# A change to a kernel

A Trainium2 kernel in Tile. Each change is traced through the code before it is run; then its result is given, and at the end why.

## The inputs

From the reference program:

~~~python
D_MODEL = 1024
BATCH = 1
SEQ = 1024
DEPTH = 2
GRID_W = 64
CTX_LEN = 256
EPS = 1e-6
LRU_WIDTH = D_MODEL
LRU_HEADS = 8
LRU_HEAD_DIM = LRU_WIDTH // LRU_HEADS
LRU_C = 8.0
CONV_W = 4
CONV_LEFT = 2
FNET_WIDTH = D_MODEL
FNET_GROUPS = 4
FNET_GROUP_DIM = FNET_WIDTH // FNET_GROUPS
EVEN_IN = 2 * (LRU_WIDTH + FNET_WIDTH)
EVEN_MIX = LRU_WIDTH + FNET_WIDTH
RET_HEADS = 4
RET_QK_DIM = D_MODEL // RET_HEADS
RET_V_DIM = 2 * D_MODEL // RET_HEADS
RET_QK = RET_HEADS * RET_QK_DIM
RET_MIX = RET_HEADS * RET_V_DIM
ODD_IN = 2 * RET_QK + 2 * RET_MIX
CHUNK = 128
ROPE_THETA = 10000.0
ROPE_FREQS = RET_QK_DIM // 4
kernel_name = 'hybrid_rglru_fourier_retention_prefix_trunk'
_drawn_inputs = setup_inputs
def setup_inputs(seed: int = 0):
    key = jax.random.key(seed)
    ks = jax.random.split(key, 21)
    n_even = (DEPTH + 1) // 2
    n_odd = DEPTH // 2
    f32 = jnp.float32
    def nrm(k, shape, scale):
        return scale * jax.random.normal(k, shape, f32)
    u = jax.random.uniform(ks[16], (n_even, 2, LRU_WIDTH), f32, 0.9, 0.999)
    a = u ** (1.0 / LRU_C)
    base_lg = jnp.log1p(-jnp.exp2(-5.0 - jnp.arange(RET_HEADS, dtype=f32)))
    return {
        'x': nrm(ks[0], (BATCH, SEQ, D_MODEL), 1.0),
        'c': nrm(ks[1], (BATCH, D_MODEL), 1.0),
        'ctx': nrm(ks[2], (BATCH, CTX_LEN, D_MODEL), 1.0),
        'c_ctx': nrm(ks[3], (D_MODEL,), 1.0),
        'mod_w': nrm(ks[4], (DEPTH, D_MODEL, 3 * D_MODEL), D_MODEL ** -0.5),
        'mod_b': nrm(ks[5], (DEPTH, 3 * D_MODEL), 0.01),
        'pre_g': 1.0 + nrm(ks[6], (DEPTH, D_MODEL), 0.02),
        'post_g': 1.0 + nrm(ks[7], (DEPTH, D_MODEL), 0.02),
        'mix_w_in': nrm(ks[8], (n_even, D_MODEL, EVEN_IN), D_MODEL ** -0.5),
        'mix_w_out': nrm(ks[9], (n_even, EVEN_MIX, D_MODEL), EVEN_MIX ** -0.5),
        'conv_w': nrm(ks[10], (n_even, CONV_W, LRU_WIDTH), CONV_W ** -0.5),
        'conv_b': nrm(ks[11], (n_even, LRU_WIDTH), 0.01),
        'lru_wa': nrm(ks[12], (n_even, 2, LRU_HEADS, LRU_HEAD_DIM, LRU_HEAD_DIM), LRU_HEAD_DIM ** -0.5),
        'lru_ba': nrm(ks[13], (n_even, 2, LRU_WIDTH), 0.01),
        'lru_wx': nrm(ks[14], (n_even, 2, LRU_HEADS, LRU_HEAD_DIM, LRU_HEAD_DIM), LRU_HEAD_DIM ** -0.5),
        'lru_bx': nrm(ks[15], (n_even, 2, LRU_WIDTH), 0.01),
        'lru_lam': jnp.log(a) - jnp.log1p(-a),
        'fnet_w': nrm(ks[17], (n_even, FNET_GROUPS, FNET_GROUP_DIM, FNET_GROUP_DIM), FNET_GROUP_DIM ** -0.5),
        'ret_w_in': nrm(ks[18], (n_odd, D_MODEL, ODD_IN), D_MODEL ** -0.5),
        'ret_w_out': nrm(ks[19], (n_odd, RET_MIX, D_MODEL), RET_MIX ** -0.5),
        'ret_log_gamma': base_lg * jnp.exp(nrm(ks[20], (n_odd, 2, RET_HEADS), 0.05)),
    }
def setup_inputs(seed=0):
    import zlib
    import numpy as np
    out = dict(_drawn_inputs(seed))
    spreads = {}
    factors = {'post_g': 2.754, 'conv_b': 4.414, 'lru_ba': 30.412, 'lru_bx': 8.0}
    for name, (base, spread) in spreads.items():
        noise = np.random.default_rng([zlib.crc32(name.encode()), seed]).standard_normal(out[name].shape)
        drawn = base * np.exp(spread * noise) if base else spread * noise
        out[name] = jnp.asarray(drawn.astype(out[name].dtype))
    for name, factor in factors.items():
        out[name] = (out[name] * factor).astype(out[name].dtype)
    return out
~~~

## The kernel

This version passes the check below. Parts that the changes do not touch are left out, as marked.

~~~python
from contextlib import ExitStack
import numpy as np
import concourse.bass as bass
import concourse.tile as tile
from concourse import mybir
F32 = mybir.dt.float32
F32R = mybir.dt.float32r
AF = mybir.ActivationFunctionType
ALU = mybir.AluOpType
AX = mybir.AxisListType
PSUM = bass.MemoryType.PSUM
DRAM = bass.MemoryType.DRAM
P = 128
D = 1024
T = 1024
TC = 256
NT = T + TC
KT = D // P
EPS = 1e-6
H = 4
NCH = T // P
OW0, OW1, OWE, OWF = [120, 140, 120, 150]
SBB = 9
FJ = 6
MP = 2
MH = 3
GT = "aux"
WE = ['vg', 'vg']
FI = 2
POPS = [2, 2, 2, 2, 2, 3, 3, 8]
WB = 3
OWS, OWR = [150, 250]
BW1 = 3
SQ = 0
LAG = 3
BW, BS, BV, BF, BT = [2, 4, 1, 6, 3]
WRB = 3
XI = 4
CHUNKS = [(256, 512), (768, 512), (0, 256)]
def build(nc, tc, I, out, dbg=None):
    ctx = ExitStack()
    with ctx:
        _build(ctx, nc, tc, I, out, dbg or {})
def _build(ctx, nc, tc, I, out, dbg):
    def mm(o, a, b, start, stop):
        nc.tensor.matmul(o, lhsT=a, rhs=b, start=start, stop=stop)
    def low(o, x, h, eng=None):
        hh = h.bitcast(F32)
        if eng is nc.gpsimd:
            nc.gpsimd.tensor_tensor(out=o, in0=x, in1=hh, op=ALU.subtract)
        else:
            nc.vector.tensor_tensor(out=o, in0=x, in1=hh, op=ALU.subtract)
    def split(x, h, l, he="a", le="v"):
        if he == "a":
            nc.scalar.copy(h, x)
        else:
            nc.vector.tensor_copy(h, x)
        low(l, x, h, nc.gpsimd if le == "g" else None)
    def acc3(o, ah, al, bh, bl, start, stop):
        mm(o, ah, bh, start, False)
        mm(o, ah, bl, False, False)
        mm(o, al, bh, False, stop)
    def pool(name, bufs=1, side=None, space=None):
        kw = dict(name=name, bufs=bufs)
        if side:
            kw["side"] = side
        if space:
            kw["space"] = space
        if space is not DRAM:
            kw["reuse_waits"] = "tile"
        return tc.alloc_tile_pool(**kw)
    dram = pool("dram", space=DRAM)
    ya_d = dram.tile([KT, P, NT], F32, name="ya_d")
    yb_d = dram.tile([KT, P, NT], F32, name="yb_d")
    x1_d = dram.tile([KT, P, T], F32, name="x1_d")
    qs_d = dram.tile([H, P, NCH, 640], F32, name="qs_d")
    k_d = dram.tile([H, 10, P, 256], F32, name="k_d")
    v_d = dram.tile([H, 10, P, 512], F32, name="v_d")
    g_d = dram.tile([H, P, NCH, 4, P], F32, name="g_d")
    cp = pool("const")
    ones = cp.tile([P, P], F32, name="ones")
    nc.vector.memset(ones, 1.0)
    eps_t = cp.tile([P, 1], F32, name="eps_t")
    nc.vector.memset(eps_t, EPS)
    ident = cp.tile([P, P], F32, name="ident")
    sel = cp.tile([P, 2], F32, name="sel")
    nc.gpsimd.dma_start(sel, I["sel"])
    modb = cp.tile([P, 2, 24], F32, name="modb")
    nc.gpsimd.dma_start(modb, I["modb"])
    gcol = cp.tile([P, 2, 2, 8], F32, name="gcol")
    nc.gpsimd.dma_start(gcol, I["gcol"])
    convw = cp.tile([P, 5, 8], F32, name="convw")
    lrub = cp.tile([P, 3, 2, 8], F32, name="lrub")
    cc = cp.tile([P, 8, 2], F32, name="cc")
    nc.sync.dma_start(cc, I["cc"])
    s32 = cp.tile([P, 8, 32], F32, name="s32")
    nc.vector.memset(s32, 0.0)
    gs = cp.tile([P, 2, 8, 2], F32, name="gs")
    sh = cp.tile([P, 2, 8, 2], F32, name="sh")
    gp = cp.tile([P, 2, 8, 2], F32, name="gp")
    sc1 = cp.tile([P, 2, 8], F32, name="sc1")
    nc.vector.tensor_scalar(out=sc1, in0=modb[:, :, 8:16], scalar1=1.0, scalar2=None, op0=ALU.add)
    sp8 = cp.tile([P, 2, 8], F32, name="sp8")
    sn8 = cp.tile([P, 2, 8], F32, name="sn8")
    def softplus():
        t = [lp.tile([P, 2, 8], F32, name=f"spt{i}") for i in range(5)]
# ... lines 107 to 123 left out
    def mod_flush():
        while late:
            late.pop(0)()
    def mod_cols(l, parts, f, pl=None):
        a = ps.tile([P, 512], F32, tag="aux", name="mod_a", bufs=4)
        def rows(o, w):
            for k in range(8):
                j = k % 4
                nc.tensor.matmul(o[32 * j:32 * j + 32], lhsT=s32[:, k, :], rhs=w[:, k, :],
                                 start=(k < 4), stop=(k >= 4), tile_position=(0, 32 * j))
        if pl:
            raw = pl.tile([P, 8, 2 * P], F32, tag="modw", name="modw", bufs=3)
            nc.sync.dma_start(raw, I["modw0"][f])
            rows(a[:, 0:2 * P], raw)
        else:
            for i, part in enumerate(parts):
                raw = wp.tile([P, 8, P], F32, tag="wr", name="modw", bufs=WRB)
# ... lines 141 to 143 left out
        r = wp.tile([P, 2 * P], F32, tag="modr", name="modr", bufs=1)
        nc.vector.tensor_copy(r[:, :n * P], a[:, :n * P])
        def columns():
            c = ps.tile([P, 512], F32, tag="aux", name="mod_c", bufs=4)
# ... lines 148 to 159 left out
    def rstd_into(r, ss):
        nc.scalar.activation(r, ss, AF.Sqrt, bias=eps_t, scale=1.0 / D)
        nc.vector.reciprocal(r, r)
    def rstd_cols(ss, cn, res, dg):
        n = cn // P
        o = ps.tile([P, 512], F32, tag="aux", name="ssb", bufs=4)
# ... lines 166 to 168 left out
        r = cp.tile([P, 4], F32, tag="rcol", name="rcol", bufs=2)
# ... lines 170 to 173 left out
        b = ps.tile([P, 512], F32, tag="aux", name="rbc", bufs=4)
# ... lines 175 to 178 left out
    def xtile(k):
        return [xtile1(k, ci) for ci in range(3)]
    def xtile1(k, ci):
        c0, cn = CHUNKS[ci]
        if c0 == 0:
            t = xp.tile([P, 2, cn], F32R, tag=f"xc{k}", name=f"xc{k}")
            return [t[:, i, :] for i in range(2)]
        return [xp.tile([P, cn], F32R, tag=f"x{p}{k}{c0}", name=f"x{p}{k}") for p in "hl"]
    wp = pool("w0", side="right")
    ps = pool("ps0", space=PSUM)
    def wtile(src, off=0, le="g"):
        raw = wp.tile([P, 8, P], F32, tag="wr", name="wr", bufs=WRB)
        wh = wp.tile([P, 8, P], F32R, tag="wh", name="wh", bufs=2)
        wl = wp.tile([P, 8, P], F32R, tag="wl", name="wl", bufs=2)
        if off:
            with tc.high_priority(offset=off):
                nc.sync.dma_start(raw, src)
                split(raw, wh, wl, le=le)
        else:
            nc.sync.dma_start(raw, src)
            split(raw, wh, wl, le=le)
        return wh, wl
    sp = pool("start")
    hx = [xtile(f) for f in range(KT)]
    xr = [sp.tile([P, NT], F32, tag=f"xr{f}", name=f"xr{f}") for f in range(KT)]
    rs = sp.tile([P, NT], F32, name="rs")
    def load_x(ci):
        c0, cn = CHUNKS[ci]
        for f in range(KT):
            nc.sync.dma_start(xr[f][:, c0:c0 + cn], I["cT"][:, f, :] if c0 == 0 else I["xT"][:, f, c0 - TC:c0 - TC + cn])
    def stats(ci):
        c0, cn = CHUNKS[ci]
        o = ps.tile([P, 512], F32, tag="aux", name="ss", bufs=4)
        for f in range(KT):
            sq = sp.tile([P, 512], F32, tag="sq", name="sq", bufs=4)
            nc.scalar.activation(sq[:, :cn], xr[f][:, c0:c0 + cn], AF.Square)
            mm(o[:, :cn], ones, sq[:, :cn], f == 0, f == KT - 1)
        rstd_into(rs[:, c0:c0 + cn], o[:, :cn])
    def normed(f, ci):
        c0, cn = CHUNKS[ci]
        x = xr[f][:, c0:c0 + cn]
        nc.vector.tensor_tensor(out=x, in0=x, in1=rs[:, c0:c0 + cn], op=ALU.mult)
    def make_h(f, ci):
        c0, cn = CHUNKS[ci]
        s = slice(c0, c0 + cn)
        hh, hl = hx[f][ci]
        j = 1 if c0 == 0 else 0
        x = xr[f][:, s]
        nc.scalar.activation(x, x, AF.Identity, bias=sh[:, 0, f, j:j + 1], scale=gs[:, 0, f, j:j + 1])
        split(x, hh, hl, he="a" if ci == 0 else "v", le="v" if ci == 1 else "g")
# ... lines 229 to 239 left out
    pre = [(0, ci, ps.tile([P, 512], F32, tag="mm", name="pj", bufs=4)) for ci in range(3)]
    pre.append((1, 0, ps.tile([P, 512], F32, tag="mm", name="pj", bufs=4)))
# ... lines 242 to 256 left out
    def first_tile(t):
        wh, wl = w2[t]
        for ci, (c0, cn) in enumerate(CHUNKS):
            o = [o for a, b, o in pre if (a, b) == (t, ci)]
            if o:
                o = o[0]
            else:
                o = ps.tile([P, 512], F32, tag="mm", name="pj", bufs=4)
                for k in range(KT):
                    acc3(o[:, :cn], wh[:, k, :], wl[:, k, :], *hx[k][ci], k == 0, k == KT - 1)
            yield c0, cn, o
    def gemm(wh, wl, xs, chunks, name, kouter=False, tag="mm"):
        os_ = [ps.tile([P, 512], F32, tag="mm", name=name, bufs=4) for _ in chunks] if kouter else None
# ... lines 270 to 273 left out
        for i, ci in enumerate(chunks):
# ... lines 275 to 277 left out
            else:
                o = ps.tile([P, 512], F32, tag=tag, name=name, bufs=4)
# ... lines 280 to 282 left out
    def proj0(n, off, kouter=False, tag="mm"):
        if n in (0, 16):
            yield from first_tile(n // 16)
            return
        wh, wl = wtile(I["win"][n], off)
        yield from gemm(wh, wl, hx, range(3), "pj", kouter, tag)
# ... lines 289 to 292 left out
    NZ = NT + 2
    ZCH = [(258, 512), (770, 512), (0, 256)]
    tab = [None]
    def intab(ins):
        if tab[0] is not None:
            tc.add_manual_dep(ins.ins, tab[0].ins.name, mybir.DependencyInfo(mybir.DependencyClass.NoSync, mybir.DependencyReason.DATA),
                              reason="table order")
        tab[0] = ins
    fz = pool("four_z")
    def channel_mats(g):
        cd = wp.tile([P, 2, 2, P], F32, tag="wr", name="cd", bufs=WRB)
        nc.sync.dma_start(cd, I["cd"])
        fw = fz.tile([P, 2, 256], F32, tag="fw", name="fw")
        nc.sync.dma_start(fw, I["fw"][g])
        pc = ps.tile([P, 2, 256], F32, tag="aux", name="cwp", bufs=4)
# ... lines 308 to 310 left out
        f_ = fz.tile([P, 2, 256], F32, tag="cwf", name="cwf")
        h_ = fz.tile([P, 2, 256], F32R, tag="cwh", name="cwh")
        l_ = fz.tile([P, 2, 256], F32R, tag="cwl", name="cwl")
# ... lines 314 to 316 left out
    def four_z(n):
        z = fz.tile([P, NT + 2], F32, tag="z", name="z", bufs=2)
        nc.gpsimd.memset(z[:, T:T + 1], 0.0)
        nc.gpsimd.memset(z[:, NT + 1:NT + 2], 0.0)
        for c0, cn, o in proj0(n, OW0):
            d0 = T + 1 if c0 == 0 else c0 - TC
            nc.scalar.copy(z[:, d0:d0 + cn], o[:, :cn])
        return z
    nc.sync.dma_start(convw, I["convw"])
    def gate_a(n):
        sga = lq.tile([P, NT], F32, tag="sga", name="sga", bufs=2)
        for c0, cn, o in proj0(16 + n, OW1, tag=GT):
            s = sga[:, c0:c0 + cn]
            intab(nc.scalar.activation(s, o[:, :cn], AF.Sigmoid))
            nc.vector.tensor_tensor(out=s, in0=o[:, :cn], in1=s, op=ALU.mult)
        return sga
    rest = [(0, (2,), f) for f in range(KT)] + [(1, p, f) for p in ((0, 1), (2,)) for f in range(KT)]
    def mod_next():
        mod_flush()
        mod_cols(*rest.pop(0))
    def lru_in(n):
        xa = lp.tile([P, NZ + 4], F32, tag="xa", name="xa", bufs=1)
# ... lines 339 to 344 left out
        gr = lp.tile([P, 4, P], F32, tag="gr", name="gr", bufs=1)
        gh = lp.tile([P, 4, P], F32R, tag="gh", name="gh", bufs=1)
        gl = lp.tile([P, 4, P], F32R, tag="gl", name="gl", bufs=1)
        nc.sync.dma_start(gr, I["lruw"][n])
        return xa, (gr, gh, gl)
    def lru_conv(n, xa):
        z = lp.tile([P, NZ], F32, tag="z", name="zl", bufs=1)
# ... lines 352 to 359 left out
        zh = lp.tile([P, NZ], F32R, tag="zh", name="zlh", bufs=1)
        zl = lp.tile([P, NZ], F32R, tag="zl", name="zll", bufs=1)
        split(z, zh, zl, he="v")
# ... lines 363 to 366 left out
    for n in range(8):
# ... lines 368 to 370 left out
        split(gr, gh, gl, he="v")
# ... lines 372 to 376 left out
        r = [lq.tile([P, NT], F32, tag=f"r{d}", name=f"r{d}", bufs=1) for d in range(2)]
        b = [lq.tile([P, NT], F32, tag=f"b{d}", name=f"b{d}", bufs=1) for d in range(2)]
        t = [lq.tile([P, NT], F32, tag=f"t{d}", name=f"t{d}", bufs=1) for d in range(2)]
        for d in range(2):
            for gi, dst in ((0, r[d]), (1, b[d])):
                for (z0, cn), (c0, _) in zip(ZCH, CHUNKS):
                    o = ps.tile([P, 512], F32, tag="aux", name="pg", bufs=4)
# ... lines 384 to 392 left out
        for d in range(2):
            intab(nc.scalar.activation(r[d], r[d], AF.Exp, scale=sn8[:, d, n:n + 1]))
            a2 = lp.tile([P, NZ + 4], F32, tag="xa", name="a2", bufs=1)[:, :NT]
# ... lines 396 to 415 left out
    def stage(cn):
        return stg.tile([P, 512], F32, tag="st", name="st", bufs=10)[:, :cn]
    def load_raw(src, chunks):
        for k in range(KT):
# ... lines 420 to 430 left out
            yield raw
    def load_y(raws, xs, le="v"):
        for k, raw in enumerate(raws):
            for ci in raw:
                xs[k][ci] = xtile1(k, ci)
                split(raw[ci], *xs[k][ci], he="v" if ci == 2 else "a", le="v" if ci == 2 else le)
            yield
    fc = pool("fconst")
    cts = fc.tile([P, 260], F32, name="cts")
    nc.scalar.dma_start(cts, I["dftx"])
    dh = fc.tile([P, 2, 1028], F32R, name="dh")
    dl = fc.tile([P, 2, 1028], F32R, name="dl")
    COSE, COSO, SINE, SINO = (0, 258), (258, 256), (514, 256), (770, 258)
    fp = pool("four_out")
    fq = pool("four_in")
    def gate_b(n, kouter=False):
        if n < 7:
            sgb = fp.tile([P, NT], F32, tag="sgb", name="sgb", bufs=1)
        else:
            sgb = fz.tile([P, NT + 2], F32, tag="z", name="sgb", bufs=2)[:, :NT]
        for c0, cn, o in proj0(24 + n, OW0, kouter):
            intab(nc.scalar.activation(sgb[:, c0:c0 + cn], o[:, :cn], AF.Silu))
        return sgb
    def dft_tables():
        for j in range(2):
            for b in range(2):
                s = slice(b * 514, (b + 1) * 514)
                dr = wp.tile([P, 514], F32, tag="wr", name="dr", bufs=WRB)
                nc.sync.dma_start(dr, I["dftc"][:, j, s])
                split(dr, dh[:, j, s], dl[:, j, s], he="v", le="g")
    for g in range(4):
        cf, ch, cl = channel_mats(g) if g else cw0
        zz = []
        for ct in range(2):
# ... lines 465 to 468 left out
            s2 = fq.tile([P, 2], F32, tag=f"zsp{ct}", name="zsp", bufs=1)
# ... lines 470 to 472 left out
            for e, op in ((0, ALU.add), (1, ALU.subtract)):
                w = fq.tile([P, 512], F32, tag=f"ze{e}{ct}", name=f"ze{e}", bufs=1)
                wc = fq.tile([P, P], F32, tag=f"zc{e}{ct}", name=f"zc{e}", bufs=1)
# ... lines 476 to 481 left out
        zx = [fq.tile([1, 512], F32R, tag=f"zx{p}", name=f"zx{p}") for p in "hl"]
        split(zz[0][1][0:1, :], *zx)
        zcx, zsx = zz[0][2][0:1, :], zz[0][0][0:1, :]
        for i, (a, b) in enumerate(zip(*zz)):
            if i == 0:
                zs = fq.tile([P, 2], F32, tag="zss", name="zss")
# ... lines 488 to 493 left out
        for e in range(2):
            zh = fq.tile([P, 512], F32R, tag=f"zh{e}", name=f"zh{e}")
            zl = fq.tile([P, 512], F32R, tag=f"zl{e}", name=f"zl{e}")
# ... lines 497 to 511 left out
        A = {}
        Ac = []
        for e in range(2):
            wc, zh, zl = zf[e]
            for par in range(2):
                pa = ps.tile([P, 2, 256], F32, tag="aux", name="pa", bufs=4)
# ... lines 518 to 522 left out
                ah = fp.tile([P, 2, 256], F32R, tag=f"ah{e}{par}", name="ah")
                al = fp.tile([P, 2, 256], F32R, tag=f"al{e}{par}", name="al")
# ... lines 525 to 527 left out
            pa = ps.tile([P, 2, 256], F32, tag="aux", name="pac", bufs=4)
# ... lines 529 to 531 left out
            a = fp.tile([P, 256], F32, tag=f"ac{e}", name="ac")
            nc.scalar.copy(a, pa[:, 0, :])
            Ac.append(a)
        for ct in range(2):
            cs = slice(ct * P, (ct + 1) * P)
            pn = ps.tile([P, 512], F32, tag="aux", name="pn", bufs=4)
            mm(pn[:, 0:2], cf[:, 0, cs], zs, True, False)
            mm(pn[:, 0:2], cf[0:1, 1, cs], zsx, False, True)
            nb = fp.tile([P, 4], F32, tag="nb", name="nb", bufs=2)
# ... lines 541 to 545 left out
            def dftmm(e, par, blk):
                next(side, None)
                o = ps.tile([P, 512], F32, tag="aux", name="pd", bufs=4)
                b0, bn = blk
                ah, al = A[e, par]
                for j in range(2):
                    acc3(o[:, :bn], ah[:, j, cs], al[:, j, cs], dh[:, j, b0:b0 + bn], dl[:, j, b0:b0 + bn], j == 0, j == 1)
                return o
            pe = dftmm(0, 0, COSE)
            po = dftmm(0, 1, COSO)
            spe = fp.tile([P, 258], F32, tag="spe", name="spe")
            nc.scalar.activation(spe[:, 0:258:2], pe[:, 0:258:2], AF.Identity, bias=nb[:, 0:1], scale=1.0)
            nc.scalar.activation(spe[:, 1:258:2], pe[:, 1:258:2], AF.Identity, bias=nb[:, 2:3], scale=1.0)
            u = fp.tile([P, 256], F32, tag="u", name="u")
# ... lines 560 to 564 left out
            sqe = fp.tile([P, 256], F32, tag="sqe", name="sqe")
            nc.scalar.copy(sqe, qe[:, 0:256])
            v = fp.tile([P, 256], F32, tag="v", name="v")
# ... lines 568 to 570 left out
            y = fp.tile([P, NT], F32, tag="y", name="y", bufs=1)
            L = TC
# ... lines 573 to 578 left out
            pcx = ps.tile([P, 2, 130], F32, tag="aux", name="pcx", bufs=4)
            for e in range(2):
                mm(pcx[:, e, :], Ac[e][:, cs], cts[:, e * 130:(e + 1) * 130], True, True)
            spc = fp.tile([P, 256], F32, tag="u", name="spc")
# ... lines 583 to 598 left out
    def w1tile(src, off, le="g"):
        i = turn[0] % 4
        turn[0] += 1
        raw = (wb if i // 2 else wa).tile([P, 4, 256], F32, tag="wr", name="wr1", bufs=2)
        if i == 3:
            wh, wl = [wb.tile([P, 4, 256], F32R, tag=n, name="w1") for n in ("sx", "sy")]
        else:
            wh, wl = [(wb if i // 2 else wa).tile([P, 4, 256], F32R, tag=n, name="w1", bufs=2 - i // 2) for n in ("wh", "wl")]
        with tc.high_priority(offset=off):
            nc.sync.dma_start(raw, src)
            split(raw, wh, wl, le=le)
        return wh, wl
# ... lines 611 to 613 left out
    acc = [[(al if c0 else ac).tile([P, cn], F32, tag=f"acc{f}{c0}", name=f"acc{f}") for c0, cn in CHUNKS] for f in range(KT)]
    cidx = {c0: ci for ci, (c0, _) in enumerate(CHUNKS)}
    def outproj0(f, half, xs, chunks, kouter=False):
        wh, wl = w1tile(I["wout0"][f, half], OWE, WE[half][f % 2])
        wh, wl = [w.rearrange("p k (j m) -> p (k j) m", j=2) for w in (wh, wl)]
        yield from gemm(wh, wl, xs, chunks, "po", kouter)
    ssum = ep.tile([P, NT], F32, name="ssum")
    mskE = stage(512).rearrange("p (a n) -> p a n", n=P)
    nc.sync.dma_start(mskE, I["mskE"])
    lg = lc.tile([P, 8], F32, name="lg")
    nc.sync.dma_start(lg, I["lg"].partition_broadcast(P))
    kx = lc.tile([P, 6], F32, name="kx")
# ... lines 626 to 628 left out
    qd = lc.tile([P, H, 2, P], F32, name="qd")
    kd = lc.tile([P, H, 6], F32, name="kd")
    cdec = lc.tile([P, 8], F32, name="cdec")
    msk = stg.tile([P, H, P], F32, name="msk")
# ... lines 633 to 645 left out
    nc.scalar.activation(cdec, lg, AF.Exp, scale=128.0)
    nc.vector.tensor_scalar(out=kd, in0=kd, scalar1=1.0 / 16, scalar2=None, op0=ALU.mult)
    def first_half(chunks):
        for f in range(KT):
            for c0, cn, o in outproj0(f, 0, yx, chunks, f == KT - 1):
                nc.scalar.copy(acc[f][cidx[c0]], o[:, :cn])
            yield
    def second_half(chunks):
        for f in range(KT):
            for c0, cn, o in outproj0(f, 1, yx, chunks):
# ... lines 656 to 660 left out
                else:
                    sq = ep.tile([P, 512], F32, tag="sq", name="sq", bufs=2)[:, :cn]
# ... lines 663 to 667 left out
    def load_xi(f, ci, t):
        c0, cn = CHUNKS[ci]
        nc.sync.dma_start(t, I["cT"][:, f, :] if c0 == 0 else I["xT"][:, f, c0 - TC:c0 - TC + cn])
        return t
    def boundary(ci):
# ... lines 673 to 681 left out
        for f in range(KT):
# ... lines 683 to 694 left out
            else:
                sq = ep.tile([P, 512], F32, tag="sq", name="sq2", bufs=2)[:, :cn]
# ... lines 697 to 703 left out
        def h1(f):
            a = acc[f][ci]
            nc.vector.tensor_tensor(out=a, in0=a, in1=r2, op=ALU.mult)
            nc.scalar.activation(a, a, AF.Identity, bias=sh[:, 1, f, j:j + 1], scale=gs[:, 1, f, j:j + 1])
            return a
# ... lines 709 to 729 left out
    def steps(gen, n):
        for _ in range(n):
            if next(gen, 0) == 0:
                return
    def both(*gens):
        gens = list(gens)
        while gens:
            for g in list(gens):
                if next(g, 0) == 0:
                    gens.remove(g)
                else:
                    yield
# ... lines 742 to 752 left out
    def rest_of(got, raws):
        yield from got
        yield from raws
# ... lines 756 to 777 left out
        def __init__(self, i, off):
            self.t = [w1tile(I["w1"][i, :, 4 * a:4 * a + 4, :], off, "vg"[a]) for a in range(2)]
        def __call__(self, part, k, c):
            return self.t[k // 4][part][:, k % 4, c]
    ALLC = slice(0, 256)
    def tok_group(w, j, name):
        o = ps.tile([P, 512], F32, tag="aux", name=name, bufs=4)
        for k in range(KT):
            x = [t[:, j * P:(j + 1) * P] for t in hx[k][2]]
            acc3(o[:, 0:256], *x, w(0, k, ALLC), w(1, k, ALLC), k == 0, k == KT - 1)
        return o[:, 0:256]
    def ctx_out(w, j, dst):
        o = tok_group(w, j, "pkc")
        t = stage(256)
        nc.scalar.copy(t, o)
        nc.sync.dma_start(dst, t)
    for h in range(H):
        for i in range(3):
            w = Pair(h * 6 + 1 + i, OWF)
            for j in range(2):
                ctx_out(w, j, v_d[h, j, :, (i - 1) * 256:i * 256] if i else k_d[h, j])
# ... lines 799 to 803 left out
    over = tx.tile([P, 512], F32R, name="spare")
    def again(f, ci):
        return al.tile([P, 512], F32R, tag=f"acc{f}{CHUNKS[ci][0]}", name=f"t{f}")
    for k in range(4):
        t4, (t3, t2) = acc[k + 4][0], [acc[f][1] for f in (k, k + 4)]
        for n, t, le in (("t2", t2, "vg"[k % 2]), ("t3", t3, "v"), ("t4", t4, "v")):
            if n == "t2":
                p = [xp.tile([P, 512], F32R, tag=f"xc{i}", name=f"xt{i}") for i in (k, k + 4)]
# ... lines 812 to 820 left out
    rope = rp.tile([P, 2, T], F32, name="rope")
    nc.sync.dma_start(rope, I["rope"])
    def load_qk(h, c):
        x = stage(512)
        nc.sync.dma_start(x, qs_d[h, :, c, 0:512])
        return x
    def chunk_k(h, c, x):
        o = ps.tile([P, 384], F32, tag="aux", name="pkt", bufs=4)
        for m in range(2):
            mm(o[:, 256:384], x[:, m * P:(m + 1) * P], x[:, 256 + m * P:256 + (m + 1) * P], m == 0, m == 1)
        for m in range(2):
            nc.tensor.transpose(o[:, m * P:(m + 1) * P], x[:, m * P:(m + 1) * P], ident)
        t = stage(384)
        nc.scalar.copy(t[:, 0:256], o[:, 0:256])
        nc.sync.dma_start(k_d[h, 2 + c], t[:, 0:256])
        nc.vector.tensor_tensor(out=t[:, 256:384], in0=o[:, 256:384], in1=msk[:, h, :], op=ALU.mult)
        nc.sync.dma_start(qs_d[h, :, c, 512:640], t[:, 256:384])
    def rope_out(h, col, hf, a, b):
        cs, sn = rope[:, 0, hf * 512:(hf + 1) * 512], rope[:, 1, hf * 512:(hf + 1) * 512]
        tm = [stage(512) for i in range(4)]
        for i, (x, y) in enumerate(((a, cs), (b, sn), (b, cs), (a, sn))):
            nc.vector.tensor_tensor(out=tm[i], in0=x, in1=y, op=ALU.mult)
        for m, op in ((0, ALU.subtract), (1, ALU.add)):
            t = tm[2 * m]
            nc.gpsimd.tensor_tensor(out=t, in0=t, in1=tm[2 * m + 1], op=op)
            nc.sync.dma_start(qs_d[h, :, hf * 4:(hf + 1) * 4, col + m * P:col + (m + 1) * P], t.rearrange("p (c n) -> p c n", n=P))
    def qk_out(h, half, hf, x):
        rope_out(h, 256 - 256 * half, hf, *x)
    def v_out(h, half, hf, x):
        for i in range(2):
            j = 2 + 4 * hf + 2 * i
            nc.sync.dma_start(v_d[h, j:j + 2, :, half * 256:(half + 1) * 256].rearrange("j p c -> p j c"),
                              x[i].rearrange("p (j c) -> p j c", j=2))
    def g_out(h, half, hf, x):
        for m in range(2):
            t = x[m]
            nc.scalar.activation(t, t, AF.Silu)
            nc.sync.dma_start(g_d[h, :, hf * 4:(hf + 1) * 4, 2 * half + m, :], t.rearrange("p (c n) -> p c n", n=P))
    def unit(i, tokens_out, emit, h, side):
        A = {}
        with tc.high_priority(offset=OWR):
            for j, (n, ct, kh) in enumerate((("a", 0, 0), ("c", 1, 0), ("d", 1, 1), ("b", 0, 1))):
                A[n] = (wb if j // 2 else wa).tile([P, 4, 256], F32, tag="wr", name="wr3", bufs=2)
                nc.sync.dma_start(A[n], I["w1"][i + ct, :, 4 * kh:4 * kh + 4, :])
            A["s1"], A["s2"] = [wb.tile([P, 4, 256], F32R, tag=n, name="wr3").bitcast(F32) for n in ("sx", "sy")]
# ... lines 866 to 869 left out
        def product(n, hn):
            with tc.high_priority(offset=OWS):
# ... lines 872 to 876 left out
                wh, wl = [(wb if q else wa).tile([P, 4, 256], F32R, tag=n, name="w3", bufs=2 - q) for n in ("wh", "wl")]
# ... lines 878 to 880 left out
            os_ = [ps.tile([P, 512], F32, tag=tag, name="pst", bufs=4) for _ in range(2)]
# ... lines 882 to 892 left out
        def add(p, q, o=None):
            r = o or [stage(512) for _ in range(2)]
            for i in range(2):
                nc.vector.tensor_tensor(out=r[i], in0=p[i], in1=q[i], op=ALU.add)
            return r
        def tmp(n):
            return [w3_.tile([P, 512], F32, tag=f"{n}{i}", name=n) for i in range(2)]
        X = product("a", "a")
# ... lines 901 to 903 left out
        C = add(s1, product("b", "c"))
        emit(h, 0, 0, C)
        Z = product("s1", "t1")
# ... lines 907 to 912 left out
    def chunks_k(h):
        yield
        x = load_qk(h, 0)
        yield
        for c in range(NCH):
            nx = load_qk(h, c + 1) if c < NCH - 1 else None
            chunk_k(h, c, x)
            x = nx
            yield
# ... lines 922 to 937 left out
    gk_ = pool("retk")
    gp_ = pool("retb")
    ga_ = pool("reta")
    hacc = [ga_.tile([P, T], F32, tag=f"ha{f}", name=f"ha{f}") for f in range(KT)]
    fss = {t: ga_.tile([P, n], F32, tag=f"fss{t}", name=f"fss{t}") for t, n in ((0, 512), (512, 256), (768, 256))}
    def load_kv(h, j):
        kr = gk_.tile([P, 256], F32, tag="kr", name="kr", bufs=3)
        vr = gk_.tile([P, 512], F32, tag="vr", name="vr", bufs=3)
        nc.sync.dma_start(kr, k_d[h, j])
        nc.sync.dma_start(vr, v_d[h, j])
        vh = gk_.tile([P, 512], F32R, tag="vh", name="vh", bufs=3)
        vl = gk_.tile([P, 512], F32R, tag="vl", name="vl", bufs=3)
        split(vr, vh, vl, le="g")
        return kr, vh, vl
    def kdec(kr, col):
        kh = gk_.tile([P, 256], F32R, tag="kh", name="kh", bufs=3)
        kl = gk_.tile([P, 256], F32R, tag="kl", name="kl", bufs=3)
        nc.scalar.activation(kh, kr, AF.Copy, scale=col)
        nc.vector.scalar_tensor_tensor(out=kl, in0=kr, scalar=col, in1=kh.bitcast(F32), op0=ALU.mult, op1=ALU.subtract)
        return kh, kl
    def dstate(ks, vs, m, o, start, stop):
        acc3(o, ks[0][:, m * P:(m + 1) * P], ks[1][:, m * P:(m + 1) * P], vs[0], vs[1], start, stop)
    def final(t0, n):
        c = 512 // n
        xi = {}
        def load(f):
            t = gp_.tile([P, c, n], F32R, tag="wl" if c > 1 and f == 6 else "wh", name="fxi", bufs=WB).bitcast(F32)
            nc.sync.dma_start(t, x1_d[f:f + c, :, t0:t0 + n].rearrange("k p t -> p k t"))
            for i in range(c):
                xi[f + i] = t[:, i, :]
        for f in range(0, min(4 * c, KT), c):
            if f < 3 * c or c > 1:
                load(f)
        res = []
        dg = gp_.tile([P, 512], F32R, tag="wl", name="dg", bufs=WB).bitcast(F32)[:, :n]
        st = rstd_cols([fss[t0][:, :n]], n, res, dg)
        def rows(f):
            for i in range(f, f + 2):
                t = hacc[i][:, t0:t0 + n]
                nc.vector.scalar_tensor_tensor(out=t, in0=t, scalar=gp[:, 1, i, 0:1], in1=res[0], op0=ALU.mult, op1=ALU.mult)
                (nc.vector if i % 3 == 2 and t0 else nc.gpsimd).tensor_tensor(out=t, in0=t, in1=xi[i], op=ALU.add)
                nc.sync.dma_start(out[:, i, t0:t0 + n], t)
                if c == 1 and i + 3 < KT:
                    load(i + 3)
        return [lambda: next(st), lambda: next(st)] + [lambda f=f: rows(f) for f in range(0, KT, 2)]
    kept = {}
    def outproj1(h, t0, n, ys, f):
        if f in kept:
            wh, wl = kept[f]
        else:
            raw = gp_.tile([P, 4, P], F32, tag="wr", name="wr2", bufs=WB)
            if h < H - 1:
                wh = gp_.tile([P, 4, P], F32R, tag="wh", name="wh2", bufs=WB)
                wl = gp_.tile([P, 4, P], F32R, tag="wl", name="wl2", bufs=WB)
            else:
                w = gp_.tile([P, 2, 512], F32R, tag="sb", name="wk", bufs=SBB)
# ... lines 994 to 996 left out
        o = ps.tile([P, 512], F32, tag="mm", name="ph", bufs=4)[:, :n]
# ... lines 998 to 1000 left out
        dst = hacc[f][:, t0:t0 + n]
# ... lines 1002 to 1005 left out
        if h == H - 1:
            ss = fss[t0][:, :n]
            if f == 0:
                nc.scalar.activation(ss, dst, AF.Square)
            else:
                sq = gp_.tile([P, 512], F32R, tag="wl", name="fsq", bufs=WB).bitcast(F32)[:, :n]
# ... lines 1012 to 1025 left out
    def left_states(h):
        st = {"sb": [None] * NCH}
        kv = [load_kv(h, j) for j in range(2)]
        st["sf"] = gp_.tile([P, 2, 512], F32, tag="sf", name="sf", bufs=3)
        st["sb"][7] = gp_.tile([P, 2, 512], F32, tag="sb", name="sb", bufs=SBB)
        for d, dst in ((1, st["sb"][7]), (0, st["sf"])):
            ks = [kdec(kv[j][0], kd[:, h, 2 + 2 * d + j:3 + 2 * d + j]) for j in range(2)]
            for m in range(2):
                o = ps.tile([P, 512], F32, tag="aux", name="pds", bufs=4)
                for j in range(2):
                    dstate(ks[j], kv[j][1:], m, o, j == 0, j == 1)
                nc.scalar.copy(dst[:, m, :], o)
        yield st
        for c in range(7, 0, -1):
            kr, vh, vl = load_kv(h, 2 + c)
            kb = kdec(kr, kd[:, h, 1:2])
            sb = st["sb"]
            sb[c - 1] = gp_.tile([P, 2, 512], F32, tag="sb", name="sb", bufs=SBB)
            for m in range(2):
                o = ps.tile([P, 512], F32, tag="aux", name="pds", bufs=4)
                dstate(kb, (vh, vl), m, o, True, True)
                nc.vector.scalar_tensor_tensor(out=sb[c - 1][:, m, :], in0=sb[c][:, m, :], scalar=cdec[:, H + h:H + h + 1], in1=o,
                                               op0=ALU.mult, op1=ALU.add)
            yield None
    def fwd_chunk(h, st, c):
        sf, sb = st["sf"], st["sb"]
        qr = gp_.tile([P, 384], F32, tag="qr", name="qr", bufs=2)
        nc.sync.dma_start(qr, qs_d[h, :, c, 256:640])
        gt = gp_.tile([P, 4, P], F32, tag="gt", name="gt2", bufs=2)
        nc.sync.dma_start(gt, g_d[h, :, c])
        kr, vh, vl = load_kv(h, 2 + c)
        ops = []
        sch = gp_.tile([P, P], F32R, tag="sch", name="sch", bufs=2)
        scl = gp_.tile([P, P], F32R, tag="scl", name="scl", bufs=2)
        split(qr[:, 256:384], sch, scl)
        o = ps.tile([P, 512], F32, tag="mm", name="po", bufs=4)
        acc3(o, sch, scl, vh, vl, True, False)
        for d, sd in ((0, sf), (1, sb[c])):
            q = gp_.tile([P, 2, P], F32, tag="qf", name="qf", bufs=2)
            qh = gp_.tile([P, 2, P], F32R, tag="qh", name="qh", bufs=2)
            ql = gp_.tile([P, 2, P], F32R, tag="ql", name="ql", bufs=2)
            for m in range(2):
                nc.vector.tensor_tensor(out=q[:, m, :], in0=qr[:, m * P:(m + 1) * P], in1=qd[:, h, d, :], op=ALU.mult)
            split(q, qh, ql)
            for m in range(2):
                sth = ga_.tile([P, 512], F32R, tag=f"sh{d}{m}", name="sth", bufs=1)
                stl = ga_.tile([P, 512], F32R, tag=f"sl{d}{m}", name="stl", bufs=1)
                split(sd[:, m, :], sth, stl, le="g" if d else "v")
                acc3(o, qh[:, m, :], ql[:, m, :], sth, stl, False, d == 1 and m == 1)
        if "o" in dbg:
            od = gp_.tile([P, 512], F32, tag="od", name="od", bufs=1)
            nc.vector.tensor_copy(od, o)
            nc.sync.dma_start(dbg["o"][h, c], od)
        if c < 7:
            kf = kdec(kr, kd[:, h, 0:1])
            sf2 = gp_.tile([P, 2, 512], F32, tag="sf", name="sf", bufs=3)
            for m in range(2):
                po = ps.tile([P, 512], F32, tag="aux", name="pds", bufs=4)
                dstate(kf, (vh, vl), m, po, True, True)
                nc.vector.scalar_tensor_tensor(out=sf2[:, m, :], in0=sf[:, m, :], scalar=cdec[:, h:h + 1], in1=po,
                                               op0=ALU.mult, op1=ALU.add)
            st["sf"] = sf2
        st6 = gp_.tile([P, 6], F32, tag="st6", name="st6", bufs=3)
        mv = gp_.tile([P, 4], F32, tag="mv", name="mv", bufs=3)
        nc.vector.bn_stats(st6, o)
        nc.vector.bn_aggr(mv[:, 0:2], st6)
        nc.scalar.activation(mv[:, 2:3], mv[:, 1:2], AF.Sqrt, bias=eps_t, scale=1.0)
        nc.vector.reciprocal(mv[:, 2:3], mv[:, 2:3])
        nc.vector.scalar_tensor_tensor(out=mv[:, 3:4], in0=mv[:, 0:1], scalar=-1.0, in1=mv[:, 2:3], op0=ALU.mult, op1=ALU.mult)
        hn = gp_.tile([P, 512], F32, tag="hn", name="hn", bufs=2)
        nc.scalar.activation(hn, o, AF.Identity, bias=mv[:, 3:4], scale=mv[:, 2:3])
        yield
        pt = ps.tile([P, 4, P], F32, tag="aux", name="pt", bufs=4)
        for m in range(4):
            nc.tensor.transpose(pt[:, m, :], hn[:, m * P:(m + 1) * P], ident)
        yf = gp_.tile([P, 4, P], F32, tag="yf", name="yf", bufs=1)
        nc.vector.tensor_tensor(out=yf, in0=pt, in1=gt, op=ALU.mult)
        if c % 4 == 0:
            st["ys"] = (ga_.tile([P, 4, 512], F32R, tag="yh", name="yh", bufs=2), ga_.tile([P, 4, 512], F32R, tag="yl", name="yl", bufs=2))
        cs = slice((c % 4) * P, (c % 4 + 1) * P)
        ys = st["ys"]
        split(yf, ys[0][:, :, cs], ys[1][:, :, cs], le="g")
    todo = []
    nxt = left_states(0)
    st = next(nxt)
    for _ in nxt:
        pass
    def finish(h, c, st, gen):
        next(gen, None)
        parts = []
        if c % 4 == 3 and (c == 3 or h < H - 1):
            parts = [(c // 4 * 512, 512)]
        elif h == H - 1 and c in (5, 7):
            parts = [((c - 1) * P, 256)]
        for t0, n in parts:
            todo.extend([lambda f=f, h=h, t0=t0, n=n, ys=st["ys"]: outproj1(h, t0, n, ys, f) for f in range(KT)])
    def pop(n):
        for _ in range(n):
            if todo:
                todo.pop(0)()
# ... lines 1126 to 1140 left out
        st = st2
# ... lines 1142 to 1151 left out
def _consts():
# ... lines 1153 to 1163 left out
    def tw(s, n, fn):
        a = (s[..., None] * np.arange(n)) % T
        return (fn(2 * np.pi * a / T) / 32).astype(f32)
# ... lines 1167 to 1176 left out
    col = np.tile(np.arange(64, dtype=f32), 16)
# ... lines 1178 to 1187 left out
    col = lambda v: v.reshape(*v.shape[:-1], -1, P)
# ... lines 1189 to 1197 left out
    cols = np.arange(4 * D)
# ... lines 1199 to 1215 left out
def kernel(**inputs):
# ... lines 1217 to 1219 left out
    arrays, I = {}, {}
    given = _layout(**{k: np.asarray(v) for k, v in inputs.items()})
    given.update(_consts())
    for name, v in given.items():
        v = np.ascontiguousarray(v)
        arrays[f"in_{name}"] = v
        I[name] = nc.dram_tensor(f"in_{name}", v.shape, mybir.dt.from_np(v.dtype), kind="ExternalInput").ap()
    out = nc.dram_tensor("out", (P, KT, T), F32, kind="ExternalOutput").ap()
# ... lines 1228 to 1233 left out
~~~

## The check

Each version is built for the chip and then run in the instruction-level simulator with its race detector on. The run must end, and the outputs must be finite and agree with the reference within bounds. A version can fail by a data race, a semaphore race, a deadlock, NaN or inf, wrong values, a read of memory that it has not written, or a refusal by the build. The simulator fills memory that was never written with NaN and refuses most reads of bytes that still belong to an earlier tile. Tile gives a tile its slot at its first write; tiles of one tag take their slots in the order in which the code first writes them, while other ready work may be reordered; a deadlock over slots is found when the kernel is built.

## Change 1, to the kernel above

~~~diff
--- before.py
+++ after.py
@@ -35,6 +35,8 @@
 LAG = 3
 BW, BS, BV, BF, BT = [2, 4, 1, 6, 3]
 WRB = 3
+KB = 3
+VB = 9
 XI = 4
 CHUNKS = [(256, 512), (768, 512), (0, 256)]
 def build(nc, tc, I, out, dbg=None):
@@ -73,9 +75,10 @@
     ya_d = dram.tile([KT, P, NT], F32, name="ya_d")
     yb_d = dram.tile([KT, P, NT], F32, name="yb_d")
     x1_d = dram.tile([KT, P, T], F32, name="x1_d")
-    qs_d = dram.tile([H, P, NCH, 640], F32, name="qs_d")
-    k_d = dram.tile([H, 10, P, 256], F32, name="k_d")
-    v_d = dram.tile([H, 10, P, 512], F32, name="v_d")
+    qk_d = dram.tile([H, P, NCH, 512], F32, name="qk_d")
+    qs_d = dram.tile([H, NCH, P, 1280], F32, name="qs_d")
+    k_d = dram.tile([H, 10, 2, P, 512], F32, name="k_d")
+    v_d = dram.tile([H, 10, P, 2, 512], F32, name="v_d")
     g_d = dram.tile([H, P, NCH, 4, P], F32, name="g_d")
     cp = pool("const")
     ones = cp.tile([P, P], F32, name="ones")
@@ -786,16 +789,29 @@
             x = [t[:, j * P:(j + 1) * P] for t in hx[k][2]]
             acc3(o[:, 0:256], *x, w(0, k, ALLC), w(1, k, ALLC), k == 0, k == KT - 1)
         return o[:, 0:256]
-    def ctx_out(w, j, dst):
+    def k_parts(h, j, o, cols):
+        for d, i in enumerate(cols):
+            t = stage(512).bitcast(F32R)
+            col = kd[:, h, i:i + 1]
+            nc.scalar.activation(t[:, 0:256], o, AF.Copy, scale=col)
+            nc.vector.scalar_tensor_tensor(out=t[:, 256:512], in0=o, scalar=col, in1=t[:, 0:256].bitcast(F32),
+                                           op0=ALU.mult, op1=ALU.subtract)
+            nc.sync.dma_start(k_d[h, j, d], t.bitcast(F32))
+    def v_parts(h, j, half, o):
+        t = stage(512).bitcast(F32R)
+        split(o, t[:, 0:256], t[:, 256:512])
+        nc.sync.dma_start(v_d[h, j, :, :, half * 256:(half + 1) * 256], t.bitcast(F32).rearrange("p (a c) -> p a c", a=2))
+    def ctx_out(w, h, j, i):
         o = tok_group(w, j, "pkc")
-        t = stage(256)
-        nc.scalar.copy(t, o)
-        nc.sync.dma_start(dst, t)
+        if i:
+            v_parts(h, j, i - 1, o)
+        else:
+            k_parts(h, j, o, (2 + j, 4 + j))
     for h in range(H):
         for i in range(3):
             w = Pair(h * 6 + 1 + i, OWF)
             for j in range(2):
-                ctx_out(w, j, v_d[h, j, :, (i - 1) * 256:i * 256] if i else k_d[h, j])
+                ctx_out(w, h, j, i)
                 steps(bd, BV)
     steps(bd, 99)
     ac.release()
@@ -822,7 +838,7 @@
     nc.sync.dma_start(rope, I["rope"])
     def load_qk(h, c):
         x = stage(512)
-        nc.sync.dma_start(x, qs_d[h, :, c, 0:512])
+        nc.sync.dma_start(x, qk_d[h, :, c])
         return x
     def chunk_k(h, c, x):
         o = ps.tile([P, 384], F32, tag="aux", name="pkt", bufs=4)
@@ -830,11 +846,19 @@
             mm(o[:, 256:384], x[:, m * P:(m + 1) * P], x[:, 256 + m * P:256 + (m + 1) * P], m == 0, m == 1)
         for m in range(2):
             nc.tensor.transpose(o[:, m * P:(m + 1) * P], x[:, m * P:(m + 1) * P], ident)
-        t = stage(384)
-        nc.scalar.copy(t[:, 0:256], o[:, 0:256])
-        nc.sync.dma_start(k_d[h, 2 + c], t[:, 0:256])
-        nc.vector.tensor_tensor(out=t[:, 256:384], in0=o[:, 256:384], in1=msk[:, h, :], op=ALU.mult)
-        nc.sync.dma_start(qs_d[h, :, c, 512:640], t[:, 256:384])
+        k_parts(h, 2 + c, o[:, 0:256], (0, 1))
+        t = stage(256).bitcast(F32R)
+        f = t[:, P:2 * P]
+        nc.vector.tensor_tensor(out=f.bitcast(F32), in0=o[:, 256:384], in1=msk[:, h, :], op=ALU.mult)
+        split(f.bitcast(F32), t[:, 0:P], f)
+        nc.sync.dma_start(qs_d[h, c, :, 1024:1280], t.bitcast(F32))
+        for d in range(2):
+            t = stage(512).bitcast(F32R)
+            f = t[:, 256:512]
+            nc.vector.tensor_tensor(out=f.bitcast(F32).rearrange("p (m n) -> p m n", m=2), in0=x[:, 256:512].rearrange("p (m n) -> p m n", m=2),
+                                    in1=qd[:, h, d:d + 1, :].to_broadcast([P, 2, P]), op=ALU.mult)
+            split(f.bitcast(F32), t[:, 0:256], f)
+            nc.sync.dma_start(qs_d[h, c, :, 512 * d:512 * (d + 1)], t.bitcast(F32))
     def rope_out(h, col, hf, a, b):
         cs, sn = rope[:, 0, hf * 512:(hf + 1) * 512], rope[:, 1, hf * 512:(hf + 1) * 512]
         tm = [stage(512) for i in range(4)]
@@ -843,14 +867,17 @@
         for m, op in ((0, ALU.subtract), (1, ALU.add)):
             t = tm[2 * m]
             nc.gpsimd.tensor_tensor(out=t, in0=t, in1=tm[2 * m + 1], op=op)
-            nc.sync.dma_start(qs_d[h, :, hf * 4:(hf + 1) * 4, col + m * P:col + (m + 1) * P], t.rearrange("p (c n) -> p c n", n=P))
+            nc.sync.dma_start(qk_d[h, :, hf * 4:(hf + 1) * 4, col + m * P:col + (m + 1) * P], t.rearrange("p (c n) -> p c n", n=P))
     def qk_out(h, half, hf, x):
         rope_out(h, 256 - 256 * half, hf, *x)
     def v_out(h, half, hf, x):
         for i in range(2):
             j = 2 + 4 * hf + 2 * i
-            nc.sync.dma_start(v_d[h, j:j + 2, :, half * 256:(half + 1) * 256].rearrange("j p c -> p j c"),
-                              x[i].rearrange("p (j c) -> p j c", j=2))
+            t = stage(512).bitcast(F32R)
+            split(x[i], t, x[i].bitcast(F32R))
+            for a, y in enumerate((t.bitcast(F32), x[i])):
+                nc.sync.dma_start(v_d[h, j:j + 2, :, a, half * 256:(half + 1) * 256].rearrange("j p c -> p j c"),
+                                  y.rearrange("p (j c) -> p j c", j=2))
     def g_out(h, half, hf, x):
         for m in range(2):
             t = x[m]
@@ -939,22 +966,15 @@
     gp_ = pool("retb")
     ga_ = pool("reta")
     hacc = [ga_.tile([P, T], F32, tag=f"ha{f}", name=f"ha{f}") for f in range(KT)]
-    fss = {t: ga_.tile([P, n], F32, tag=f"fss{t}", name=f"fss{t}") for t, n in ((0, 512), (512, 256), (768, 256))}
-    def load_kv(h, j):
-        kr = gk_.tile([P, 256], F32, tag="kr", name="kr", bufs=3)
-        vr = gk_.tile([P, 512], F32, tag="vr", name="vr", bufs=3)
-        nc.sync.dma_start(kr, k_d[h, j])
-        nc.sync.dma_start(vr, v_d[h, j])
-        vh = gk_.tile([P, 512], F32R, tag="vh", name="vh", bufs=3)
-        vl = gk_.tile([P, 512], F32R, tag="vl", name="vl", bufs=3)
-        split(vr, vh, vl, le="g")
-        return kr, vh, vl
-    def kdec(kr, col):
-        kh = gk_.tile([P, 256], F32R, tag="kh", name="kh", bufs=3)
-        kl = gk_.tile([P, 256], F32R, tag="kl", name="kl", bufs=3)
-        nc.scalar.activation(kh, kr, AF.Copy, scale=col)
-        nc.vector.scalar_tensor_tensor(out=kl, in0=kr, scalar=col, in1=kh.bitcast(F32), op0=ALU.mult, op1=ALU.subtract)
-        return kh, kl
+    fss = {}
+    def load_k(h, j, d):
+        t = gk_.tile([P, 512], F32R, tag="k", name="kp", bufs=KB)
+        nc.sync.dma_start(t.bitcast(F32), k_d[h, j, d])
+        return t[:, 0:256], t[:, 256:512]
+    def load_v(h, j):
+        t = gk_.tile([P, 2, 512], F32R, tag="v", name="vp", bufs=VB)
+        nc.sync.dma_start(t.bitcast(F32), v_d[h, j])
+        return t[:, 0, :], t[:, 1, :]
     def dstate(ks, vs, m, o, start, stop):
         acc3(o, ks[0][:, m * P:(m + 1) * P], ks[1][:, m * P:(m + 1) * P], vs[0], vs[1], start, stop)
     def final(t0, n):
@@ -1004,6 +1024,9 @@
         else:
             nc.vector.tensor_tensor(out=dst, in0=dst, in1=o, op=ALU.add)
         if h == H - 1:
+            if not fss:
+                t = gk_.tile([P, 2, 512], F32R, tag="v", name="fss", bufs=VB).bitcast(F32).rearrange("p a n -> p (a n)")
+                fss.update({0: t[:, 0:512], 512: t[:, 512:768], 768: t[:, 768:1024]})
             ss = fss[t0][:, :n]
             if f == 0:
                 nc.scalar.activation(ss, dst, AF.Square)
@@ -1024,52 +1047,44 @@
                     for i, job in enumerate(jobs):
                         todo.insert(FI * i, job)
     def left_states(h):
-        st = {"sb": [None] * NCH}
-        kv = [load_kv(h, j) for j in range(2)]
-        st["sf"] = gp_.tile([P, 2, 512], F32, tag="sf", name="sf", bufs=3)
+        st = {"sb": [None] * NCH, "v": [None] * NCH}
+        vs = [load_v(h, j) for j in range(2)]
+        st["sf"] = gp_.tile([P, 2, 512], F32, tag="sf", name="sf", bufs=2)
         st["sb"][7] = gp_.tile([P, 2, 512], F32, tag="sb", name="sb", bufs=SBB)
         for d, dst in ((1, st["sb"][7]), (0, st["sf"])):
-            ks = [kdec(kv[j][0], kd[:, h, 2 + 2 * d + j:3 + 2 * d + j]) for j in range(2)]
+            ks = [load_k(h, j, d) for j in range(2)]
             for m in range(2):
                 o = ps.tile([P, 512], F32, tag="aux", name="pds", bufs=4)
                 for j in range(2):
-                    dstate(ks[j], kv[j][1:], m, o, j == 0, j == 1)
+                    dstate(ks[j], vs[j], m, o, j == 0, j == 1)
                 nc.scalar.copy(dst[:, m, :], o)
         yield st
         for c in range(7, 0, -1):
-            kr, vh, vl = load_kv(h, 2 + c)
-            kb = kdec(kr, kd[:, h, 1:2])
+            kb = load_k(h, 2 + c, 1)
+            st["v"][c] = load_v(h, 2 + c)
             sb = st["sb"]
             sb[c - 1] = gp_.tile([P, 2, 512], F32, tag="sb", name="sb", bufs=SBB)
             for m in range(2):
                 o = ps.tile([P, 512], F32, tag="aux", name="pds", bufs=4)
-                dstate(kb, (vh, vl), m, o, True, True)
+                dstate(kb, st["v"][c], m, o, True, True)
                 nc.vector.scalar_tensor_tensor(out=sb[c - 1][:, m, :], in0=sb[c][:, m, :], scalar=cdec[:, H + h:H + h + 1], in1=o,
                                                op0=ALU.mult, op1=ALU.add)
             yield None
     def fwd_chunk(h, st, c):
         sf, sb = st["sf"], st["sb"]
-        qr = gp_.tile([P, 384], F32, tag="qr", name="qr", bufs=2)
-        nc.sync.dma_start(qr, qs_d[h, :, c, 256:640])
+        qt = gp_.tile([P, 1280], F32R, tag="qt", name="qt", bufs=2)
+        nc.sync.dma_start(qt.bitcast(F32), qs_d[h, c])
         gt = gp_.tile([P, 4, P], F32, tag="gt", name="gt2", bufs=2)
         nc.sync.dma_start(gt, g_d[h, :, c])
-        kr, vh, vl = load_kv(h, 2 + c)
-        ops = []
-        sch = gp_.tile([P, P], F32R, tag="sch", name="sch", bufs=2)
-        scl = gp_.tile([P, P], F32R, tag="scl", name="scl", bufs=2)
-        split(qr[:, 256:384], sch, scl)
+        vh, vl = st["v"][c] if c else load_v(h, 2)
+        sch, scl = qt[:, 1024:1024 + P], qt[:, 1024 + P:1280]
         o = ps.tile([P, 512], F32, tag="mm", name="po", bufs=4)
         acc3(o, sch, scl, vh, vl, True, False)
         for d, sd in ((0, sf), (1, sb[c])):
-            q = gp_.tile([P, 2, P], F32, tag="qf", name="qf", bufs=2)
-            qh = gp_.tile([P, 2, P], F32R, tag="qh", name="qh", bufs=2)
-            ql = gp_.tile([P, 2, P], F32R, tag="ql", name="ql", bufs=2)
+            qh, ql = [qt[:, 512 * d + 256 * a:512 * d + 256 * (a + 1)].rearrange("p (m n) -> p m n", m=2) for a in range(2)]
             for m in range(2):
-                nc.vector.tensor_tensor(out=q[:, m, :], in0=qr[:, m * P:(m + 1) * P], in1=qd[:, h, d, :], op=ALU.mult)
-            split(q, qh, ql)
-            for m in range(2):
-                sth = ga_.tile([P, 512], F32R, tag=f"sh{d}{m}", name="sth", bufs=1)
-                stl = ga_.tile([P, 512], F32R, tag=f"sl{d}{m}", name="stl", bufs=1)
+                stp = ga_.tile([P, 2, 512], F32R, tag="sp", name="stp", bufs=3)
+                sth, stl = stp[:, 0, :], stp[:, 1, :]
                 split(sd[:, m, :], sth, stl, le="g" if d else "v")
                 acc3(o, qh[:, m, :], ql[:, m, :], sth, stl, False, d == 1 and m == 1)
         if "o" in dbg:
@@ -1077,8 +1092,8 @@
             nc.vector.tensor_copy(od, o)
             nc.sync.dma_start(dbg["o"][h, c], od)
         if c < 7:
-            kf = kdec(kr, kd[:, h, 0:1])
-            sf2 = gp_.tile([P, 2, 512], F32, tag="sf", name="sf", bufs=3)
+            kf = load_k(h, 2 + c, 0)
+            sf2 = gp_.tile([P, 2, 512], F32, tag="sf", name="sf", bufs=2)
             for m in range(2):
                 po = ps.tile([P, 512], F32, tag="aux", name="pds", bufs=4)
                 dstate(kf, (vh, vl), m, po, True, True)
~~~

### Trace

1. Hunks in diff order.
 - Constants `KB = 3`, `VB = 9`.
 - DRAM: `qk_d` is new; `qs_d`, `k_d` and `v_d` change shape to hold high/low pairs.
 - `ctx_out` now goes through `k_parts` and `v_parts` (tag "st", 10 slots; reads `kd`).
 - `load_qk` reads `qk_d`. `chunk_k` writes k parts, score parts and two scaled q parts (reads `qd`, `msk`).
 - `rope_out` writes `qk_d`. `v_out` splits in place and stores both parts.
 - `load_kv` and `kdec` give way to `load_k` (tag "k", 3) and `load_v` (tag "v", 9). `fss` becomes a late tile of tag "v".
 - `left_states` keeps v tiles in `st["v"]`; "sf" drops from 3 to 2 slots.
 - `fwd_chunk` uses one "qt" tile (2 slots), "sp" (3 slots), the kept v tiles, and "sf" with 2.

2. Producers and shapes in DRAM. `k_parts` writes `k_d[h, j, d]`, shape [P, 512], with high in 0:256 and low in 256:512. `load_k` returns exactly those halves. For context rows the columns are `(2 + j, 4 + j)`: d=0 gives 2+j and d=1 gives 4+j, which equals the old `2 + 2 * d + j`. For token chunks `(0, 1)` gives column 0 at d=0 (forward, `load_k(h, 2 + c, 0)`) and column 1 at d=1 (backward). These match the removed `kdec` calls.

3. v. `v_parts` writes `v_d[h, j, :, :, half*256:...]` from a tile viewed as (a c), a=2; `load_v` reads [P, 2, 512]. Context `i` = 1, 2 gives halves 0, 1. `v_out` writes part a for j:j+2, 256 columns. All ten j, both parts and both halves are written before the retention loads. The DRAM tiles are tracked by Tile, so removing the SBUF splits removes no needed wait.

4. q and scores. `rope_out` writes q at column 256 (half 0) and k at 0 (half 1) of `qk_d`, 512 wide. `chunk_k` scales `x[:, 256:512]` with `qd[:, h, d:d + 1, :]`, [P,1,P] broadcast to [P,2,P]. It stores at 512*d, high first. `fwd_chunk` reads 512*d + 256*a. Scores occupy 1024:1152 and 1152:1280 on both sides. All 1280 columns have a writer.

5. In-place splits. `split(f.bitcast(F32), t[:, 0:P], f)`: the scalar copy reads f, then the vector subtract reads f and writes f element for element. A single-source overlap hazard does not apply, since source and destination coincide exactly and the op is `tensor_tensor`, which has no two-port mode. Tile orders the ScalarE read before the VectorE write. The same holds in `v_out`.

6. Engines and memories. `k_parts` reads `o` in PSUM on ScalarE and on VectorE with one PSUM input; `v_parts` uses le="v". GpSimd gets no PSUM operand. DMA moves SBUF and DRAM only, with F32 on both sides, so no cast is asked of a sync-queue DMA. F32R matmul operands now arrive by a DMA viewed as F32. Their bytes were written as F32R before the store. The Trainium skill does not say whether a builder check follows that, so no fault is claimed.

7. `kd` and `qd` come from `lc`. The 1/16 scaling of `kd` is printed before `ctx_out`, and both tables were already read in the last phase before the change, so the pool lives. Part of `qd`'s fill is in left-out lines.

8. Tag "st", 10 slots. `chunk_k` takes five short-lived tiles in turn, with x and nx held. Each releases after its own DMA, without needing a later one. `rope_out` already needed four together. `v_out` holds two results plus one t. No cycle is visible.

9. Tag "v", 9 slots. Head 0: two context tiles and v7..v1 make 9. Chunk 0's own tile takes a released context slot. Next head: its two context tiles against v1..v7 gives 7+2 = 9, and chunk 0's tile can use a slot once any is released. v7 of head 1 can take one of the context slots, which are used up before the first yield. Late in the loop, after chunk c, 7-c old tiles remain against at most about c+1 new. `fss` comes in the last head, after chunk 3, where v1 to v3 are gone. This fits, if slots are taken from the free pool.

10. Tags "k", "sp" and "qt". Two context k tiles per d, then one per chunk; three suffice. "sp" tiles end with their own matmuls. "qt" lives for one chunk. None is held across heads.

11. Space. retk loses 3+6+12+6 = 27 KiB and gains 6+36 = 42. retb loses 3+2+6+4 = 15 and gains 10. reta loses 16+4 = 20 and gains 12. Net +2 KiB; the total cannot be formed from the printed lines.

12. Tag "sf", 2 slots. Writers are `nc.scalar.copy(dst[:, m, :], o)` for `st["sf"]` before `yield st`, and the `scalar_tensor_tensor` into `sf2` with `in0=sf[:, m, :]` in chunks 0 to 6. Within one head the old `sf` and `sf2` must coexist, because `sf2` is written while `sf` is read: two slots. Is the next head's `sf` also live then? It is written in the first step of `left_states(h + 1)` and read first in chunk 0 of head h+1.

13. Where that first step runs is in lines 1126 to 1140, left out and unchanged. Printed facts bear on it. `left_states` yields 8 times (1 + 7) against 8 chunks per head. The result is kept as `st2`, handed over by `st = st2` after the chunks. "sb" has 9 slots, exactly 8 of the current head plus the next head's `sb[7]`. "sf" had 3, exactly two for the chain plus one for the next head. All this agrees with one step per chunk from the start of the head.

14. With that interleaving, head 0: S0 is written before the loop. If the step follows chunk 0: A0 (chunk 0) takes slot 2, S0 is released, and S1 (head 1) takes its slot. Chunk 1 then needs A1. A0 cannot go, because A1's own write reads it. S1 cannot go, because its readers are in head 1, behind the whole chain (`st["sf"]` handed over, and later "sf" tiles written after A1). If the step precedes chunk 0, then S0 and S1 fill both slots, and A0 waits the same way. Reordering does not help, since tiles of one tag are first written in code order. A cycle closes and the build finds it. It would be avoided only if the first step came after chunk 6.

15. Weighing: data layout, scaling, engines and the other tags hold on the printed lines. The open point is "sf" at two slots, a tile held across heads beside a two-tile chain. The hidden driver decides it, but the printed counts point to an early first step. A deadlock over the "sf" slots at the build is the forecast, with some room for a late start.

Verdict before the run: it deadlocks (chance of passing: 36 in 100).

### Result

The version deadlocked.

~~~text
DeadlockException: Deadlock detected!
Tile sf_14293 (needed by I-14298, InstTensorScalarPtr from kernel.py::1100) is waiting for a slot of tag 'sf' (without tag= or offset=, a tile's tag is its name) of pool 'retb' (bufs=2); all of that tag's slots are held by sf_14193, sf_14217.
Tile pt_14393 (needed by I-14394, InstMatmult from kernel.py::1115) is waiting for a slot of tag 'aux' of pool 'ps0' (bufs=4); all of that tag's slots are held by pds_14294, pds_14299, pds_14374, pds_14379.
Tile gt2_14419 (needed by I-14420, InstDMACopy from kernel.py::1078) is waiting for a slot of tag 'gt' of pool 'retb' (bufs=2); all of that tag's slots are held by gt2_14261, gt2_14341.
Tile qt_14495 (needed by I-14496, InstDMACopy from kernel.py::1076) is waiting for a slot of tag 'qt' (without tag= or offset=, a tile's tag is its name) of pool 'retb' (bufs=2); all of that tag's slots are held by qt_14339, qt_14417.
Tile kp_14527 (needed by I-14528, InstDMACopy from kernel.py::972) is waiting for a slot of tag 'k' of pool 'retk' (bufs=3); all of that tag's slots are held by kp_14402, kp_14449, kp_14480.
Tile vp_14680 (needed by I-14681, InstDMACopy from kernel.py::976) is waiting for a slot of tag 'v' of pool 'retk' (bufs=9); all of that tag's slots are held by vp_14054, vp_14069, vp_14084, vp_14099, vp_14114, vp_14326, vp_14404, vp_14482, vp_14560.
Tile wh2_14714 (needed by I-14717, InstTensorCopy from kernel.py::57) is waiting for a slot of tag 'wh' of pool 'retb' (bufs=3); all of that tag's slots are held by wh2_14574, wh2_14594, wh2_14694.
Tile wr2_14916 (needed by I-14919, InstDMACopy from kernel.py::1015) is waiting for a slot of tag 'wr' of pool 'retb' (bufs=3); all of that tag's slots are held by wr2_14713, wr2_14811, wr2_14831.
If the tiles on a line above must be live at the same time, raise bufs= for their tag or give some of them another tag.
  line 1243, in kernel: with tile.TileContext(nc) as tc:
~~~

## Trying a fix

Step 14 found it: in the message's first line, two "sf" slots are held (sf_14193, sf_14217) and the `sf2` write at 1100 waits as sf_14293. The chain must leave the next head a slot; updating `sf` in place does so without the 4 KiB of a third slot.

~~~diff
--- before.py
+++ after.py
@@ -1094,11 +1094,9 @@
         if c < 7:
             kf = load_k(h, 2 + c, 0)
-            sf2 = gp_.tile([P, 2, 512], F32, tag="sf", name="sf", bufs=2)
             for m in range(2):
                 po = ps.tile([P, 512], F32, tag="aux", name="pds", bufs=4)
                 dstate(kf, (vh, vl), m, po, True, True)
-                nc.vector.scalar_tensor_tensor(out=sf2[:, m, :], in0=sf[:, m, :], scalar=cdec[:, h:h + 1], in1=po,
+                nc.vector.scalar_tensor_tensor(out=sf[:, m, :], in0=sf[:, m, :], scalar=cdec[:, h:h + 1], in1=po,
                                                op0=ALU.mult, op1=ALU.add)
-            st["sf"] = sf2
         st6 = gp_.tile([P, 6], F32, tag="st6", name="st6", bufs=3)
         mv = gp_.tile([P, 4], F32, tag="mv", name="mv", bufs=3)
~~~

Each head then needs one "sf" tile, so the current and the next head fill two slots and the head after takes the older one. Both splits of `sf` read it before the update, and Tile orders that write after them; input and output coincide exactly. Pool sizes stay as they were. What remains is a second fault hidden by the deadlock, in "v" or the values; the counts for "v" fit nine slots. Chance of passing: 84 in 100.

The patched version passed the check.

The run confirms that one "sf" tile per head, updated in place, ends the deadlock and that the values hold; the patched version was not run on a chip. It cures the fault, keeps two slots for "sf" and the rest of the change, and gives up one overlap: the update of each half of `sf` must now wait for the split that reads that half. A third slot at both allocations would be another place, if room is made for its 4 KiB.

## Why change 1 failed

The rule comes from the message: a tile that waits for a slot of its tag can never be written if the tiles in the slots end only after that write. An out-of-place chain therefore needs two slots for its links, and one more for a state of the next head written early. In the kernel before the change, `bufs=3` for `sf` supplied that slot.

On a chip. The build stops while the instructions are being ordered, so no program exists and nothing reaches a chip.

The trace in hindsight. Step 14 decided it. Its first alternative, a step after chunk 0, fits the instruction numbers; its second, "If the step precedes chunk 0", likely did not occur.

Step 10 is false in "then one per chunk": for c from 1 to 6 two k tiles are loaded, `load_k(h, 2 + c, 1)` and `load_k(h, 2 + c, 0)`.

Step 13 rested on left-out driver lines, inferred from counts; the result settles that the next head's state is written early. The space sum of step 11 recounts to +2 KiB, and the patched version leaves it there. The trace named no second fault, and the passing run shows none.

To carry over. When a change lowers `bufs` for a tag that carries a chain, count the old link, the new link written from it unless the update is in place, and any tile of that tag written for the next outer trip before the chain's last new link, if its readers come after the chain.
